# A change to a kernel

A Trainium2 kernel in raw Bass for eight cores. Each change is traced through the code before it is run; then its result is given, and at the end why.

## The inputs

From the reference program:

~~~python
D_MODEL = 1024
BATCH = 16
SEQ = 256
DEPTH = 2
DEC_BATCH = 4
DEC_SEQ = 2048
GRID_W = 64
N_DIR = 2
S5_WIDTH = D_MODEL // 2
S5_GROUP_CH = 16
S5_GROUPS = S5_WIDTH // S5_GROUP_CH
S5_STATE = 64
GLA_WIDTH = D_MODEL // 2
GLA_HEADS = 4
GLA_DV = GLA_WIDTH // GLA_HEADS
GLA_DK = GLA_DV // 2
GLA_KEY_WIDTH = GLA_HEADS * GLA_DK
GLA_GATE_RANK = 16
GLA_GATE_NORM = 16.0
GLA_CHUNK = 32
EPS = 1e-6
IN_WIDTHS = (S5_WIDTH, S5_WIDTH, GLA_KEY_WIDTH, GLA_KEY_WIDTH, GLA_WIDTH, GLA_WIDTH, GLA_GATE_RANK, D_MODEL, D_MODEL)
D_IN = sum(IN_WIDTHS)
def setup_inputs(seed: int = 0) -> dict:
    key = jax.random.key(seed)
    ks = jax.random.split(key, 32)
    nrm = lambda i, shape, s=1.0: s * jax.random.normal(ks[i], shape, jnp.float32)
    d = D_MODEL
    lam_im_base = math.pi * jnp.arange(S5_STATE, dtype=jnp.float32)
    return {
        'x_prompt': nrm(0, (BATCH, SEQ, d)),
        'x_sample': nrm(1, (DEC_BATCH, DEC_SEQ, d)),
        'c': nrm(2, (DEC_BATCH, d)),
        'state_s5_re': nrm(3, (DEC_BATCH, DEPTH, N_DIR, S5_GROUPS, S5_STATE), 0.3),
        'state_s5_im': nrm(4, (DEC_BATCH, DEPTH, N_DIR, S5_GROUPS, S5_STATE), 0.3),
        'state_gla': nrm(5, (DEC_BATCH, DEPTH, N_DIR, GLA_HEADS, GLA_DK, GLA_DV), 0.3),
        'c_ctx': nrm(6, (d,)),
        'norm_g': 1.0 + nrm(7, (DEPTH, d), 0.02),
        'w_mod': nrm(8, (DEPTH, d, 3 * d), d ** -0.5),
        'b_mod': nrm(9, (DEPTH, 3 * d), 0.02),
        'w_in': nrm(10, (DEPTH, d, D_IN), d ** -0.5),
        'gla_wg_up': nrm(11, (DEPTH, N_DIR, GLA_GATE_RANK, GLA_KEY_WIDTH), GLA_GATE_RANK ** -0.5),
        'gla_bg': nrm(12, (DEPTH, N_DIR, GLA_KEY_WIDTH), 0.1),
        'gla_norm_g': 1.0 + nrm(13, (DEPTH, GLA_WIDTH), 0.02),
        's5_lam_re': -0.5 + nrm(14, (DEPTH, N_DIR, S5_GROUPS, S5_STATE), 0.01),
        's5_lam_im': lam_im_base + nrm(15, (DEPTH, N_DIR, S5_GROUPS, S5_STATE), 0.01),
        's5_log_dt': jax.random.uniform(ks[16], (DEPTH, N_DIR, S5_GROUPS), jnp.float32,
                                        math.log(1e-3), math.log(1e-1)),
        's5_b_re': nrm(17, (DEPTH, S5_GROUPS, S5_STATE, S5_GROUP_CH), (2 * S5_GROUP_CH) ** -0.5),
        's5_b_im': nrm(18, (DEPTH, S5_GROUPS, S5_STATE, S5_GROUP_CH), (2 * S5_GROUP_CH) ** -0.5),
        's5_c_re': nrm(19, (DEPTH, S5_GROUPS, S5_GROUP_CH, S5_STATE), S5_STATE ** -0.5),
        's5_c_im': nrm(20, (DEPTH, S5_GROUPS, S5_GROUP_CH, S5_STATE), S5_STATE ** -0.5),
        's5_d': nrm(21, (DEPTH, S5_WIDTH)),
        'w_glu': nrm(22, (DEPTH, S5_WIDTH, S5_WIDTH), S5_WIDTH ** -0.5),
        'b_glu': nrm(23, (DEPTH, S5_WIDTH), 0.02),
        'w_pa': nrm(24, (DEPTH, S5_WIDTH, d), S5_WIDTH ** -0.5),
        'w_pb': nrm(25, (DEPTH, GLA_WIDTH, d), GLA_WIDTH ** -0.5),
        'w_o': nrm(26, (DEPTH, d, d), d ** -0.5),
        'final_norm_g': 1.0 + nrm(27, (d,), 0.02),
    }
~~~

## The kernel

This version passes the check below. Parts that the changes do not touch are left out, as marked.

~~~python
import math
import numpy as np
from contextlib import ExitStack
import concourse.bass as bass
import concourse.mybir as mybir
from concourse.bass_utils import run_bass_kernel_spmd
F32 = mybir.dt.float32
BF16 = mybir.dt.bfloat16
I32 = mybir.dt.int32
AF = mybir.ActivationFunctionType
ALU = mybir.AluOpType
AP = bass.AP
D = 1024
DIN = 4624
DEPTH = 2
NSEG = 8
T = NSEG * 256
NT = T // 128
NTT = T // 512
NR = T // 16
NK = 24
RING = 7
NROW = T // 64
NP = NROW + 64
MAGIC = 12582912.0
TWO_PI = 2.0 * math.pi
class Stream:
    def __init__(self, sem, name, step, known):
        self.sem, self.name, self.step, self.n = sem, name, step, 0
        self.known = known
        self.at = {}
    def inc(self, ins, *key):
        self.n += self.step
        self.at[key] = self.n
        ins.then_inc(self.sem, self.step)
        return ins
    def value(self, key):
        if key in self.at:
            return self.at[key]
        return self.known[self.name][key] if self.known is not None else 1
class Eng:
# ... lines 42 to 44 left out
    def wait_ge(self, st, *key):
        v = st.value(key)
        if self.seen.get(st.name, 0) < v:
            self.i.wait_ge(st.sem, v)
            self.seen[st.name] = v
    def on(self, ins, st, *key):
        v = st.value(key)
        if self.seen.get(st.name, 0) < v:
            ins._wait_ge(st.sem, v)
            self.seen[st.name] = v
        return ins
def build(known=None):
# ... lines 57 to 59 left out
    def stream(name, step=1):
        streams[name] = Stream(es.enter_context(nc.semaphore(name)), name, step, known)
        return streams[name]
    pe, act, dve, pool, sp = Eng(nc.tensor), Eng(nc.scalar), Eng(nc.vector), Eng(nc.gpsimd), Eng(nc.sync)
    def din(name, shape):
        return nc.dram_tensor(name, list(shape), F32, kind="ExternalInput")
    def dout(name, shape):
        return nc.dram_tensor(name, list(shape), F32, kind="ExternalOutput")
# ... lines 68 to 89 left out
    xs_d = nc.dram_tensor("xs_scr", [128, 8 * T], F32, kind="Internal")
    TB_Bt = [nc.dram_tensor("tb_bt%d" % l, [128, 16384], BF16, kind="Internal") for l in range(DEPTH)]
# ... lines 92 to 95 left out
    class Region:
        def __init__(self, start):
            self.top = start
        def __call__(self, name, cols, dt, parts=128):
            off = self.top
            self.top = off + (cols * size[dt] + 31) // 32 * 32
            return nc.alloc_sbuf_tensor_at(name, [parts, cols], dt, offset=off)
    def V(t, rowlen, off, dims, p0=0, np_=128):
        return AP(t, p0 * rowlen + off, [[rowlen, np_]] + [list(d) for d in dims])
# ... lines 105 to 107 left out
    WBF = [keep("wbf%d" % i, 2048, BF16) for i in range(RING)]
# ... lines 109 to 120 left out
    modv = keep("modv", 24, F32)
    gs = keep("gs", 8, F32)
    gate_l = keep("gate_l", 8, F32)
    fng = keep("fng", 8, F32)
# ... lines 125 to 127 left out
    vecs = [keep("vecs%d" % l, 44, F32) for l in range(DEPTH)]
    PH = keep.top
# ... lines 130 to 132 left out
    r = Region(PH)
    XT = [r("xt%d" % i, 8 * 512, F32) for i in range(2)]
    sq0 = r("sq0", 8 * 512, BF16)
    rstd0 = r("rstd0", 512, F32)
    rstmp0 = r("rstmp0", 512, F32)
# ... lines 138 to 142 left out
    pidx = r("pidx", 2 + NP, F32)
    freq = r("freq", 2, F32)
# ... lines 145 to 158 stand in the diff
            b = lambda n, c, dt: r(n + tag, c, dt)
            self.Tz = [b("Tz_m%d" % i, 3072, BF16) for i in range(2)]
# ... lines 161 to 164 left out
            self.Bc = b("Bc", 512, F32)
            self.Cc = b("Cc", 512, F32)
# ... lines 167 to 190 left out
    Bt = r("Bt", 16384, BF16)
# ... lines 192 to 214 left out
    nbg = r("nbg", 4, F32)
# ... lines 216 to 235 left out
    PS = [es.enter_context(nc.psum_tensor("ps%d" % i, [128, 512], F32)) for i in range(8)]
    PSB = [p.bitcast(BF16) for p in PS]
    def hTs(kt, t0, n):
        return hT[:, kt * T + t0: kt * T + t0 + n]
    s_const = stream("const")
# ... lines 241 to 247 stand in the diff
    s_pos = stream("pos")
    s_posa = stream("posa")
    s_xin = [stream("xin_%d" % i, 16) for i in range(2)]
    s_xadd = stream("xadd")
    s_xst = [stream("xst_%d" % i, 16) for i in range(2)]
    s_nsq = stream("nsq")
    s_nmm = stream("nmm")
    s_nrt = stream("nrt")
    s_nre = stream("nre")
    s_nx = stream("nx")
    s_hT = stream("hT_done")
# ... lines 259 to 266 left out
    s_tin = stream("tab_in", 16)
# ... lines 268 to 281 left out
    s_so = stream("s5_out", 16)
# ... lines 283 to 293 left out
    s_nbg = stream("nbg_v")
# ... lines 295 to 317 left out
    s_mm = stream("mg_mm")
    s_ma = stream("mg_a")
# ... lines 320 to 328 stand in the diff
    for b in range(12):
        wblk("mod", 0, b, w_mod_d, 8, b * 256, 256)
    for l in range(DEPTH):
# ... lines 332 to 343 left out
        for part, (wp, mcol) in enumerate(((w_pa_d, 2576), (w_pb_d, 3600))):
            for b in range(4):
                wblk("p%d" % part, l, b, wp, 4, b * 256, 256)
                wblk("m%d" % part, l, b, w_in_d, 8, mcol + b * 256, 256)
                if l + 1 < DEPTH:
                    k = part * 4 + b
                    for i in range(k * 12 // 8, (k + 1) * 12 // 8):
                        wblk("mod", l + 1, i, w_mod_d, 8, i * 256, 256)
        for b in range(4):
            wblk("wo", l, b, w_o_d, 8, b * 256, 256)
# ... lines 354 to 361 stand in the diff
        return w, kt, c0, n
    def w_view(name, l, i):
        w, kt, c0, n = w_shape(name, l, i)
        return WBF[ring[(name, l, i)] % RING][:, 0:kt * n].rearrange("p (k n) -> p k n", k=kt)
    def w_end(name, l, i):
        if name == "mod":
            return s_mod_mm, (l, i)
        if name == "u":
            return s_um, (l, 15)
        if name == "ga":
            return s_gam, (l, i * 2 + 1, NTT - 1)
        if name == "glu":
            return s_lm, (l, 3, NTT - 1)
        if name == "gl":
            return s_glm, (l, NTT - 1)
        if name in ("q", "k"):
            return s_qm, (l, i, name, NTT - 1)
        if name == "v":
# ... lines 380 to 385 stand in the diff
        while issued[0] <= order[(name, l, i)]:
# ... lines 387 to 404 stand in the diff
        if l == 1:
            pool.wait_ge(s_lgm, 0, 1, 1, NTT - 1)
        with nc.allow_non_contiguous_dma(reason="small"):
            s_wgu.inc(pool.i.dma_start(out=wgu.rearrange("r (d n) -> r d n", d=2), in_=wgu_d.ap()[l].rearrange("d r n -> r d n")), l)
    def pe_w(name, l, i):
        pe.wait_ge(s_win[ring[(name, l, i)] % RING], name, l, i)
        return w_view(name, l, i)
# ... lines 412 to 465 left out
        s_par.inc(s.dma_start(out=flags[:], in_=flags_d.ap()), "flags")
        s_par.inc(s.dma_start(out=condT[:], in_=cond_d.ap()), "cond")
        s_par.inc(s.dma_start(out=fng[:], in_=fng_d.ap()), "fng")
# ... lines 469 to 481 left out
    def sp_tab_in_store(l, b, i):
        jq, d, n = b // 2, b % 2, b * 2 + i
        sp.wait_ge(s_ta, l, "stg", b, i)
        dst = AP(TB_Bt[l], (jq * 4 + i * 2) * 1024 + d * 128, [[16384, 128], [256, 8], [1, 128]])
        s_tst[n % 2].inc(sp.i.dma_start(out=dst, in_=V(TAB[l].stg[n % 2], 1024, 0, [[128, 8], [1, 128]])), l, b, i)
    def sp_tab_gt_store(l, b):
        jq, d = b // 2, b % 2
        sp.wait_ge(s_tv, l, "GTc", b)
# ... lines 490 to 494 left out
    def tables_end(eng, l):
        for d in range(2):
            eng.wait_ge(s_tst[d], l, 7, d)
            eng.wait_ge(s_tgo[d], l, 6 + d)
            eng.wait_ge(s_tzo[d], l, 2 + d)
        eng.wait_ge(s_tao, l)
        eng.wait_ge(s_tp, l, "AA")
        eng.wait_ge(s_tm, l, "Z", 7, 1)
    def sp_x(tt):
        if tt >= 2:
            sp.wait_ge(s_hT, 0, tt - 2)
            sp.wait_ge(s_xst[tt % 2], tt - 2)
        src = V(x_d, 8 * T, tt * 512, [[T, 8], [1, 512]])
        s_xin[tt % 2].inc(sp.i.dma_start(out=V(XT[tt % 2], 4096, 0, [[512, 8], [1, 512]]), in_=src), tt)
    def sp_xs(tt):
        sp.wait_ge(s_xadd, tt)
        dst = V(xs_d, 8 * T, tt * 512, [[T, 8], [1, 512]])
        s_xst[tt % 2].inc(sp.i.dma_start(out=dst, in_=V(XT[tt % 2], 4096, 0, [[512, 8], [1, 512]])), tt)
    def sp_tables_in(l):
        s = sp.i
        tables_end(sp, l)
        if l == 0:
            sp.wait_ge(s_hT, 0, NTT - 1)
# ... lines 518 to 528 stand in the diff
    def sp_tables_in2(l):
        sp.wait_ge(s_xm, l, 15)
        for d in range(2):
            s_tin3.inc(sp.i.dma_start(out=GT[d][:], in_=TB_GT[l][d].ap()), l, 1 + d)
    def sp_s5_out(l):
        sp.wait_ge(s_cv, l, "end")
        s_so.inc(sp.i.dma_start(out=s5o_d.ap()[l], in_=E[1][:]), l)
# ... lines 536 to 543 left out
    def sp_gla_out(l, c, k, d):
        si = 2 * d + (k // 2) % 2
# ... lines 546 to 570 stand in the diff
        if b == 0 and l == 1:
            pe.wait_ge(s_lgv, 0, 1, 1, "KE")
            pe.wait_ge(s_ov, 0, 1, 1, NTT - 1)
        for oc in range(2):
            col = b * 2 + oc
            for kt in range(8):
# ... lines 577 to 588 stand in the diff
        pe.wait_ge(s_nsq, l, tt)
        for c in range(8):
            mm = pe.i.matmul(PS[bank][:], onesD[:], sq[:, c * 512:(c + 1) * 512], start=(c == 0), stop=(c == 7))
        s_nmm.inc(mm, l, tt)
    def act_norm_rt(l, tt, rs_tmp, rstd, bank):
        s_nrt.inc(act.on(act.i.activation(rs_tmp[:], PS[bank][:], AF.Ln, bias=eps_t[:, 0:1], scale=1.0), s_nmm, l, tt), l, tt)
        act.wait_ge(s_nrt, l, tt)
# ... lines 596 to 603 stand in the diff
        act.wait_ge(s_mod, l, "gs")
# ... lines 605 to 610 stand in the diff
    def dve_pos():
        dve.wait_ge(s_posa, "freq")
        for c in range(4):
            ins = dve.i.tensor_scalar(pang[:, c * NP:(c + 1) * NP], pidx[:, 2:2 + NP], freq[:, (c % 2):(c % 2) + 1],
                                      (c // 2) * (math.pi / 2), ALU.mult, ALU.add)
        s_pos.inc(ins, "ang")
# ... lines 617 to 620 left out
    def dve_range(st, key, t1, t2, ang):
        st.inc(dve.i.tensor_scalar(t1, ang, 1.0 / TWO_PI, MAGIC, ALU.mult, ALU.add), *key, 1)
        dve.wait_ge(st, *key, 1)
        st.inc(dve.i.tensor_scalar(t1, t1, -MAGIC, None, ALU.add), *key, 2)
        dve.wait_ge(st, *key, 2)
        st.inc(dve.i.scalar_tensor_tensor(t2, t1, -TWO_PI, ang, ALU.mult, ALU.add), *key, 3)
        dve.wait_ge(st, *key, 3)
        st.inc(dve.i.tensor_scalar(t2, t2, -math.pi, math.pi, ALU.max, ALU.min), *key)
    def dve_x(tt):
        xt = XT[tt % 2]
        dve.wait_ge(s_xin[tt % 2], tt)
        dve.wait_ge(s_pos, "pet")
        for h in range(2):
            xv = V(xt, 4096, h * 2048, [[512, 4], [64, 8], [1, 64]])
            if h == 0:
                pv = V(pet, 4 * NP, tt * 8, [[NP, 4], [1, 8], [0, 64]])
            else:
                pv = V(pet, 4 * NP, NROW, [[NP, 4], [0, 8], [1, 64]])
            ins = dve.i.tensor_tensor(xv, xv, pv, ALU.add)
        s_xadd.inc(ins, tt)
    def dve_tables(l):
# ... lines 642 to 650 left out
        for comp, dst in ((0, t.lrd), (1, t.th)):
            op(v.tensor_tensor(V(dst, 32, 0, [[16, 2], [1, 16]]), V(t.lam, 64, comp * 16, [[32, 2], [1, 16]]),
# ... lines 653 to 658 left out
            op(v.tensor_tensor(V(t.mag, W // 2, d * 384, [[NK, 16], [1, NK]]), V(t.lrd, 32, d * 16, [[1, 16], [0, NK]]), kb, ALU.mult), "mag", d)
# ... lines 660 to 672 stand in the diff
        half = [[16, 2], [1, 16]]
        w1, w2 = V(t.Ddg, 512, 0, half), V(t.Ddg, 512, 32, half)
        w3, den = V(t.Ddg, 512, 64, half), V(t.Ddg, 512, 96, half)
        op(v.tensor_scalar(w1, are, -1.0, None, ALU.add), "z1")
        op(v.tensor_tensor(den, lr, lr, ALU.mult), "z2")
        op(v.tensor_tensor(w2, li, li, ALU.mult), "z3")
        op(dve.on(v.tensor_tensor(den, den, w2, ALU.add), s_tv, l, "z3"), "z4")
# ... lines 680 to 682 left out
        op(dve.on(v.tensor_tensor(w2, w2, w3, ALU.add), s_tv, l, "z7"), "z8")
# ... lines 684 to 688 left out
        dve.wait_ge(s_tv, l, "zoh")
# ... lines 690 to 709 stand in the diff
            q = [[m, 4], [16, nk], [1, 16]]
# ... lines 711 to 717 stand in the diff
        def toeplitz(b, g2):
# ... lines 719 to 727 left out
            op(dve.on(v.tensor_tensor(tzv, V(t.Ddg, 512, 0, t128) if d == 0 else tzv, V(t.tz1, 512, 0, t128), ALU.add), s_tv, l, "tz1", b, g2), "tz", b, g2)
            dve.wait_ge(s_tv, l, "tz", b, g2)
        for b in range(9):
            for i in range(2):
                if b < 8:
                    d = b % 2
                    if b >= 2:
                        dve.wait_ge(s_tm, l, "Z", b - 2, 1)
                        if i == 1:
# ... lines 737 to 751 stand in the diff
            act.wait_ge(s_ov, 0, 1, 1, NTT - 1)
            act.wait_ge(s_om, 0, 1, 1, NTT - 1)
        s_ta.inc(act.on(act.i.activation(t.ldt[:], t.ldt[:], AF.Exp), s_par2[l], "all"), l, "dt")
        yield
# ... lines 756 to 758 left out
        yield
        yield
        for b in range(-1, 8):
            for i in range(2):
                if b >= 0:
                    jq, d, n = b // 2, b % 2, b * 2 + i
                    act.wait_ge(s_tm, l, "Bt", b, i)
                    if n >= 2:
                        act.wait_ge(s_tst[n % 2], l, (n - 2) // 2, i)
                    for comp in range(2):
                        ins = act.i.copy(V(t.stg[n % 2], 1024, comp * 64, [[256, 4], [128, 2], [1, 64]]), V(PSB[6], 1024, comp * 128, [[256, 4], [64, 2], [1, 64]]))
# ... lines 770 to 774 left out
    def pe_tables(l):
        t = TAB[l]
        for _ in range(3):
            yield
        for b in range(-1, 8):
            for i in range(2):
                if b >= 0:
                    d = b % 2
                    pe.wait_ge(s_tv, l, "BtT", b)
# ... lines 784 to 792 left out
                    pe.wait_ge(s_tv, l, "GTc", b)
                    pe.wait_ge(s_tv, l, "GTp", b)
# ... lines 795 to 807 left out
    def sp_tables(l):
        for _ in range(3):
            yield
        for b in range(-1, 8):
            for i in range(2):
# ... lines 813 to 818 left out
                yield
        sp_tab_tz_store(l, 3)
        sp.wait_ge(s_tp, l, "AA")
        s_tao.inc(sp.i.dma_start(out=TB_A[l].ap(), in_=TAB[l].AA[:]), l)
# ... lines 823 to 828 stand in the diff
    def pe_u(l):
        if l == 1:
# ... lines 831 to 837 stand in the diff
        wv = [pe_w("u", l, wb) for wb in range(2)]
        pe.wait_ge(s_hT, l, NTT - 1)
        for s in range(16):
            if s >= 8:
                pe.wait_ge(s_uea if s % 2 == 0 else s_uev, l, s - 8)
            for wb in range(2):
                for kt in range(8):
                    mm = pe.i.matmul(PS[s % 8][:, wb * 256:(wb + 1) * 256], V(hT, 8 * T, kt * T + s, [[16, 128]]), wv[wb][:, kt, :], start=(kt == 0), stop=(kt == 7))
# ... lines 846 to 854 left out
    def s5_space(eng, l):
# ... lines 856 to 862 stand in the diff
            tables_end(eng, 0)
            eng.wait_ge(s_tv, 0, "tz", 7, 1)
            eng.wait_ge(s_nx, 0, NTT - 1)
            for tt in range(NTT):
                eng.wait_ge(s_xst[tt % 2], tt)
            eng.wait_ge(s_hT, 0, NTT - 1)
# ... lines 869 to 880 left out
    def pe_x(l):
        pe.wait_ge(s_tin, l)
# ... lines 883 to 911 left out
    def dve_chain(l):
# ... lines 913 to 919 left out
        if l == 1:
            dve.wait_ge(s_so, 0)
# ... lines 922 to 961 left out
    def pe_ga(l):
        for q in range(16):
            oc, tt = q // 4, q % 4
            wv = pe_w("ga", l, oc // 2)
# ... lines 966 to 972 left out
    def act_ga(l, q):
        oc, tt = q // 4, q % 4
        act.wait_ge(s_gam, l, oc, tt)
# ... lines 976 to 1028 left out
    def pe_glu(l):
        wv = pe_w("glu", l, 0)
        pe.wait_ge(s_yte, l, 3, 1)
        for q in range(16):
            oc, tt = q // 4, q % 4
# ... lines 1034 to 1038 left out
    def act_glu(l):
        for q in range(16):
            oc, tt = q // 4, q % 4
            act.wait_ge(s_lm, l, oc, tt)
# ... lines 1043 to 1045 left out
    def dve_glu(l):
        for q in range(16):
            oc, tt = q // 4, q % 4
            o = oc * T + tt * 512
            sg_ = sgtA[q % 2]
            s_lv.inc(dve.on(dve.i.tensor_tensor(sg_[:], yT[:, o:o + 512], sg_[:], ALU.mult), s_la, l, oc, tt), l, "t", q)
            s_lv.inc(dve.on(dve.i.tensor_tensor(ya[:, o:o + 512], ya[:, o:o + 512], sg_[:], ALU.mult), s_lv, l, "t", q), l, oc, tt)
    def pe_gla_in(l):
        wv = pe_w("gl", l, 0)
        for tt in range(NTT):
            pe.wait_ge(s_la, l, 2 + tt // 4, tt % 4)
            for kt in range(8):
                mm = pe.i.matmul(PS[tt][0:16, :], wv[:, kt, :], hTs(kt, tt * 512, 512), start=(kt == 0), stop=(kt == 7))
            s_glm.inc(mm, l, tt)
    def act_gla_in(l):
        act.wait_ge(s_lv, l, 3, NTT - 1)
# ... lines 1062 to 1069 stand in the diff
            pe.wait_ge(s_oa, l, 0, 1, NTT - 1, "rt")
            pe.wait_ge(s_ov, l, 0, 1, NTT - 1)
        for which in ("q", "k"):
            wv = pe_w(which, l, c)
            for tt in range(NTT):
# ... lines 1075 to 1079 left out
                for kt in range(8):
                    mm = pe.i.matmul(PS[g][:], wv[:, kt, :], hTs(kt, tt * 512, 512), start=(kt == 0), stop=(kt == 7))
                s_qm.inc(mm, l, c, which, tt)
                g += 1
        wv = pe_w("v", l, c)
# ... lines 1085 to 1099 left out
        for tt in range(NTT):
            s_qe.inc(act.on(act.i.mul(QF[:, tt * 512:(tt + 1) * 512], PS[tt][:], 0.125), s_qm, l, c, "q", tt), l, c, "q", tt)
        for tt in range(NTT):
# ... lines 1103 to 1108 left out
        for tt in range(NTT):
# ... lines 1110 to 1124 left out
    def act_prep(l, c):
        a = act.i
        act.wait_ge(s_nbg, l)
# ... lines 1128 to 1136 left out
        for tt in range(NTT):
# ... lines 1138 to 1208 left out
                    s_sv.inc(dve.on(v.tensor_tensor(Tn[:], PS[b][:, 0:128], GEXT[d][:], ALU.add), s_gx[d], l, c), l, c, "T", k, d)
                else:
                    keep_ = EBF[d] if k % 2 == 0 else EBL[d]
                    s_sv.inc(dve.on(v.scalar_tensor_tensor(Tn[:], Tc[:], keep_[:, pv:pv + 1], PS[b][:, 0:128], ALU.mult, ALU.add), s_sv, l, c, "T", k - 1, d), l, c, "T", k, d)
# ... lines 1213 to 1256 left out
        for i, (h2, tt) in enumerate(items):
# ... lines 1258 to 1277 left out
        for i, (h2, tt) in enumerate(items):
# ... lines 1279 to 1300 left out
        for i, (h2, tt) in enumerate(items):
# ... lines 1302 to 1307 left out
    def pe_gb(l):
        pe.wait_ge(s_oa, l, 1, 1, NTT - 1, "rt")
        pe.wait_ge(s_ov, l, 1, 1, NTT - 1)
        for q in range(16):
            oc, tt = q // 4, q % 4
            wv = pe_w("gb", l, oc // 2)
# ... lines 1314 to 1319 left out
    def act_gb(l):
        for q in range(16):
            oc, tt = q // 4, q % 4
            act.wait_ge(s_gbm, l, oc, tt)
# ... lines 1324 to 1326 left out
    def dve_gb(l):
        for q in range(16):
            oc, tt = q // 4, q % 4
            o = oc * T + tt * 512
            s_gbv.inc(dve.on(dve.i.tensor_tensor(yb[:, o:o + 512], yb[:, o:o + 512], GBT[q % 2][:], ALU.mult), s_gba, l, oc, tt), l, oc, tt)
    MERGE = [(part, b, oc2, tt) for part in range(2) for b in range(4) for oc2 in range(2) for tt in range(NTT)]
# ... lines 1333 to 1335 left out
    def pe_merge(l):
        tab = pe_tables(1) if l == 0 else iter(())
        pe.wait_ge(s_gbv, l, 3, NTT - 1)
        pe.wait_ge(s_gba, l, 3, NTT - 1)
        for q, (part, b, oc2, tt) in enumerate(MERGE):
            wp, wm = pe_w("p%d" % part, l, b), pe_w("m%d" % part, l, b)
            if q >= 2:
                pe.wait_ge(s_mv, l, *MERGE[q - 2])
            src = ya if part == 0 else yb
            b1, b2 = PS[(q % 2) * 2], PS[(q % 2) * 2 + 1]
            for kt in range(8):
                pe.i.matmul(b1[:], wm[:, kt, oc2 * 128:(oc2 + 1) * 128], hTs(kt, tt * 512, 512), start=(kt == 0), stop=(kt == 7))
            for kt in range(4):
                mm = pe.i.matmul(b2[:], wp[:, kt, oc2 * 128:(oc2 + 1) * 128], src[:, kt * T + tt * 512: kt * T + (tt + 1) * 512], start=(kt == 0), stop=(kt == 3))
            s_mm.inc(mm, l, part, b, oc2, tt)
            if l == 0:
                if q % 3 == 0:
                    step(tab)
                if (oc2, tt) == (1, NTT - 1):
                    for i in mod_of(part, b):
                        pe_mod(1, i)
        drain(tab)
    def act_merge(l):
# ... lines 1359 to 1445 stand in the diff
        pool_wgu(0)
        pool_tables(0)
        for l in range(DEPTH):
# ... lines 1449 to 1452 left out
            pool_w("wo", l, 3)
    def prog_sp():
        sp_params()
# ... lines 1456 to 1465 stand in the diff
            tab = sp_tables(1) if l == 0 else iter(())
            sp_tables_in2(l)
            sp_s5_out(l)
            sp_gext(l, 0)
            for c in range(2):
                for k in range(1, NT, 2):
                    for d in range(2):
                        sp_gla_out(l, c, k, d)
                if c == 0:
# ... lines 1475 to 1489 stand in the diff
                for k in range(1, NT, 2):
                    for d in range(2):
# ... lines 1492 to 1504 stand in the diff
            pe_x(l)
            pe_ga(l)
# ... lines 1507 to 1517 left out
    def prog_act():
        act.wait_ge(s_const, "all")
        act.wait_ge(s_par, "all")
        s_scond.inc(act.i.activation(scond[:], condT[:], AF.Silu))
# ... lines 1522 to 1535 stand in the diff
            act_x(l)
            act_chain(l)
# ... lines 1538 to 1547 left out
            act_wo(l)
    def prog_dve():
# ... lines 1550 to 1564 stand in the diff
            dve_x_ev(l)
            dve_chain(l)
# ... lines 1567 to 1583 left out
def make_core_inputs(inputs, core):
# ... lines 1585 to 1606 left out
    if is_sample:
        for comp, key in enumerate(("state_s5_re", "state_s5_im")):
            st = np.asarray(inputs[key][b], f)
            st = st.reshape(DEPTH, 2, 16, 2, 64)
            st = st.transpose(0, 3, 4, 1, 2).reshape(DEPTH, 128, 2, 16)
# ... lines 1612 to 1665 left out
~~~

## The check

Each version is built for the chip and then run in the instruction-level simulator with its race detector on. The run must end, and the outputs must be finite and agree with the reference within bounds. A version can fail by a data race, a semaphore race, a deadlock, NaN or inf, wrong values, a read of memory that it has not written, or a refusal by the build. The simulator fills memory that was never written with NaN and refuses most reads of bytes that still belong to an earlier tile.

## Change 1, to the kernel above

~~~diff
--- before.py
+++ after.py
@@ -145,14 +145,16 @@
     tab0_start = r.top
     r = Region(ya_r.top)
     mg = r("mg", 8 * T, BF16)
-    sg = r("sg", 512, F32)
+    SG = [r("sg%d" % i, 512, F32) for i in range(2)]
     tAb = r("tAb", 512, F32)
     tab1_start = r.top
-    wo = r("wo", 8192, BF16)
-    XO = [r("xo%d" % i, 8 * 512, F32) for i in range(2)]
+    XO = [None] + [r("xo%d" % i, 8 * 512, F32) for i in range(1, NTT)]
     sq1 = r("sq1", 8 * 512, BF16)
     rstd1 = r("rstd1", 512, F32)
     rstmp1 = r("rstmp1", 512, F32)
+    r = Region(PH)
+    XO[0] = r("xo0", 8 * 512, F32)
+    XN = r("xn", 8 * 512, F32)
     class Tab:
         def __init__(self, start, tag):
             r = Region(start)
@@ -241,7 +243,6 @@
     s_par = stream("par", 16)
     s_par2 = [stream("par2_%d" % l, 16) for l in range(DEPTH)]
     s_win = [stream("win_%d" % i, 16) for i in range(RING)]
-    s_wo = [stream("wo_in%d" % i, 16) for i in range(4)]
     s_scond = stream("scond")
     s_mod_mm = stream("mod_mm")
     s_mod = stream("mod")
@@ -320,9 +321,8 @@
     s_mv = stream("mg_v")
     s_wom = stream("wo_mm")
     s_wov = stream("wo_v")
-    s_xo = [stream("xo_in%d" % i, 16) for i in range(2)]
-    s_xos = [stream("xo_st%d" % i, 16) for i in range(2)]
-    s_fin = stream("fin_a")
+    s_xo = [stream("xo_in%d" % i, 16) for i in range(NTT)]
+    s_xos = [stream("xo_st%d" % i, 16) for i in range(NTT)]
     blocks = []
     def wblk(name, l, i, w, kt, c0, n):
         blocks.append((name, l, i, w, kt, c0, n))
@@ -354,8 +354,7 @@
     order = {(n, l, i): wi for wi, (n, l, i, *_) in enumerate(blocks)}
     ring = {}
     for key in order:
-        if key[0] != "wo":
-            ring[key] = len(ring)
+        ring[key] = len(ring)
     ring_key = {v: k for k, v in ring.items()}
     def w_shape(name, l, i):
         _, _, _, w, kt, c0, n = blocks[order[(name, l, i)]]
@@ -380,6 +379,8 @@
             return s_qm, (l, i, "v", NT - 1)
         if name == "gb":
             return s_gbm, (l, i * 2 + 1, NTT - 1)
+        if name == "wo":
+            return s_wom, (l, NTT - 1, i * 2 + 1)
         return s_mm, (l, int(name[1]), i, 1, NTT - 1)
     issued = [0]
     def pool_w(name, l, i):
@@ -387,18 +388,11 @@
             nm, ll, ii, w, kt, c0, n = blocks[issued[0]]
             issued[0] += 1
             src = w.ap()[ll][:, c0:c0 + n].rearrange("(k p) n -> p k n", p=128)
-            if nm == "wo":
-                if ii == 0:
-                    pool.wait_ge(s_mm, ll, 1, 3, 1, NTT - 1)
-                    if ll == 0:
-                        tables_end(pool, 1)
-                dst, st = V(wo, 8192, ii * 256, [[1024, 8], [1, 256]]), s_wo[ii]
-            else:
-                rj = ring[(nm, ll, ii)]
-                if rj >= RING:
-                    used, key = w_end(*ring_key[rj - RING])
-                    pool.wait_ge(used, *key)
-                dst, st = WBF[rj % RING][:, 0:kt * n].rearrange("p (k n) -> p k n", k=kt), s_win[rj % RING]
+            rj = ring[(nm, ll, ii)]
+            if rj >= RING:
+                used, key = w_end(*ring_key[rj - RING])
+                pool.wait_ge(used, *key)
+            dst, st = WBF[rj % RING][:, 0:kt * n].rearrange("p (k n) -> p k n", k=kt), s_win[rj % RING]
             with nc.allow_non_contiguous_dma(reason="weight block"):
                 st.inc(pool.i.dma_start(out=dst, in_=src), nm, ll, ii)
     def pool_wgu(l):
@@ -518,11 +512,12 @@
             for tt in range(NTT):
                 sp.wait_ge(s_xst[tt % 2], tt)
         else:
+            sp.wait_ge(s_wom, 0, NTT - 1, 7)
             sp.wait_ge(s_hT, 1, NTT - 1)
-            sp.wait_ge(s_wom, 0, NTT - 1, 7)
+        s_tin.inc(s.dma_start(out=Bt[:], in_=TB_Bt[l].ap()), l)
+        if l == 1:
             for tt in range(NTT):
-                sp.wait_ge(s_xos[tt % 2], 0, tt)
-        s_tin.inc(s.dma_start(out=Bt[:], in_=TB_Bt[l].ap()), l)
+                sp.wait_ge(s_xos[tt], 0, tt)
         s_tin2.inc(s.dma_start(out=AAs[:], in_=TB_A[l].ap()), l, 0)
         s_tin2.inc(s.dma_start(out=EX[:], in_=s5ext_d.ap()[l]), l)
         s_tin3.inc(s.dma_start(out=Tz[:], in_=TB_Tz[l].ap()), l, 0)
@@ -546,25 +541,28 @@
         sp.wait_ge(s_gp, l, c, k, d)
         s_so2[si].inc(sp.i.dma_start(out=glao_d.ap()[l, k // 2, d, c], in_=SX[si][:]), l, c, k, d)
     def sp_xo(l, tt):
-        if tt >= 2:
-            sp.wait_ge(s_xos[tt % 2], l, tt - 2)
-            if l == 0:
-                sp.wait_ge(s_hT, 1, tt - 2)
-        elif l == 0:
-            sp.wait_ge(s_xst[tt], NTT - 2 + tt)
-            tables_end(sp, 1)
+        if l == 0:
+            if tt == 0:
+                for q in range(NTT):
+                    sp.wait_ge(s_xst[q % 2], q)
+            else:
+                tables_end(sp, 1)
+        else:
+            sp.wait_ge(s_xos[tt], 0, tt)
+        if tt == 0:
+            sp.wait_ge(s_mm, l, 0, 3, 1, NTT - 1)
         else:
             sp.wait_ge(s_mm, l, 1, 0, 0, 0)
         src = V(xs_d, 8 * T, tt * 512, [[T, 8], [1, 512]])
-        s_xo[tt % 2].inc(sp.i.dma_start(out=V(XO[tt % 2], 4096, 0, [[512, 8], [1, 512]]), in_=src), l, tt)
+        s_xo[tt].inc(sp.i.dma_start(out=V(XO[tt], 4096, 0, [[512, 8], [1, 512]]), in_=src), l, tt)
     def sp_xos(l, tt):
         last = l == DEPTH - 1
         if last:
-            sp.wait_ge(s_fin, l, tt)
+            sp.wait_ge(s_nx, l + 1, tt)
         else:
             sp.wait_ge(s_wov, l, tt, 7)
         dst = V(y_d if last else xs_d, 8 * T, tt * 512, [[T, 8], [1, 512]])
-        s_xos[tt % 2].inc(sp.i.dma_start(out=dst, in_=V(XO[tt % 2], 4096, 0, [[512, 8], [1, 512]])), l, tt)
+        s_xos[tt].inc(sp.i.dma_start(out=dst, in_=V(XO[tt], 4096, 0, [[512, 8], [1, 512]])), l, tt)
     def pe_mod(l, b):
         wv = pe_w("mod", l, b)
         pe.wait_ge(s_scond)
@@ -577,12 +575,14 @@
                 mm = pe.i.matmul(PS[7][:, col:col + 1], wv[:, kt, oc * 128:(oc + 1) * 128], scond[:, kt:kt + 1], start=(kt == 0), stop=(kt == 7))
         s_mod_mm.inc(mm, l, b)
     def dve_mod(l):
-        dve.wait_ge(s_mod_mm, l, 11)
+        dve.wait_ge(s_mod_mm, l, 7 if l == 0 else 11)
         dve.wait_ge(s_par, "all")
         if l == 1:
             dve.wait_ge(s_hT, 0, NTT - 1)
-        s_mod.inc(dve.i.tensor_tensor(modv[:], PS[7][:, 0:24], vecs[l][:, 0:24], ALU.add), l, "mod")
+        s_mod.inc(dve.i.tensor_tensor(modv[:, 0:16], PS[7][:, 0:16], vecs[l][:, 0:16], ALU.add), l, "mod")
         s_mod.inc(dve.on(dve.i.scalar_tensor_tensor(gs[:], modv[:, 8:16], 1.0, vecs[l][:, 24:32], ALU.add, ALU.mult), s_mod, l, "mod"), l, "gs")
+    def dve_mod_gate(l):
+        s_mod.inc(dve.on(dve.i.tensor_tensor(modv[:, 16:24], PS[7][:, 16:24], vecs[l][:, 16:24], ALU.add), s_mod_mm, l, 11), l, "gate")
     def act_norm_sq(l, tt, xt, sq):
         s_nsq.inc(act.i.activation(sq[:], xt[:], AF.Square), l, tt)
     def pe_norm(l, tt, sq, bank):
@@ -596,8 +596,8 @@
         if tt >= 1:
             act.wait_ge(s_nx, l, tt - 1)
         s_nre.inc(act.i.activation(rstd[:], rs_tmp[:], AF.Exp, scale=-0.5), l, tt)
-    def dve_norm(l, tt, xt, rstd):
-        s_nx.inc(dve.on(dve.i.tensor_tensor(V(xt, 4096, 0, [[512, 8], [1, 512]]), V(xt, 4096, 0, [[512, 8], [1, 512]]),
+    def dve_norm(l, tt, xt, rstd, out):
+        s_nx.inc(dve.on(dve.i.tensor_tensor(V(out, 4096, 0, [[512, 8], [1, 512]]), V(xt, 4096, 0, [[512, 8], [1, 512]]),
                                      V(rstd, 512, 0, [[0, 8], [1, 512]]), ALU.mult), s_nre, l, tt), l, tt)
     def act_norm_out(l, tt, xt):
         act.wait_ge(s_nx, l, tt)
@@ -605,6 +605,8 @@
         for c in range(8):
             ins = act.i.activation(hTs(c, tt * 512, 512), xt[:, c * 512:(c + 1) * 512], AF.Identity, bias=modv[:, c:c + 1], scale=gs[:, c:c + 1])
         s_hT.inc(ins, l, tt)
+    FRONT = [("x", 0), ("x", 1), ("S", 2), ("pm", 0), ("n", 0), ("n", 1), ("S", 4), ("mod", 0), ("h", 0), ("h", 1), ("S", 3), ("x", 2), ("x", 3), ("S", 1),
+             ("n", 2), ("n", 3), ("h", 2), ("h", 3), ("S", 20), ("gate", 0)]
     def act_pos():
         s_posa.inc(act.on(act.i.activation(freq[:], pidx[:, 0:2], AF.Exp, scale=-math.log(10000.0) / 256.0), s_const, "pidx"), "freq")
         s_posa.inc(act.on(act.i.activation(pet[:], pt2[:], AF.Sin), s_pos, "rr"), "sin")
@@ -660,13 +662,13 @@
         op(dve.on(v.tensor_scalar(V(t.ang, W, 384, [[768, 2], [1, 384]]), V(t.ang, W, 0, [[768, 2], [1, 384]]), math.pi / 2, None, ALU.add), s_tv, l, "mag", 1), "ang2")
         dve.wait_ge(s_tv, l, "ang2")
         dve_range(s_tv, (l, "rr"), t.tA[:], t.tB[:], t.ang[:])
-        yield
+        yield "slot"
         dve.wait_ge(s_ta, l, "sc")
         for comp in range(2):
             op(v.tensor_tensor(V(t.apw, W, comp * 384, [[768, 2], [1, 384]]), V(t.sc, W, (1 - comp) * 384, [[768, 2], [1, 384]]),
                                V(t.mag, W // 2, 0, [[384, 2], [1, 384]]), ALU.mult), "apw" if comp else "apw0")
         dve.wait_ge(s_tv, l, "apw")
-        yield
+        yield "slot"
         two = [[32, 2], [1, 16]]
         lr, li = V(t.lam, 64, 0, two), V(t.lam, 64, 16, two)
         are, aim = V(t.apw, W, 8, [[768, 2], [NK, 16]]), V(t.apw, W, 384 + 8, [[768, 2], [NK, 16]])
@@ -690,20 +692,24 @@
         def cmul(key, o_re, o_im, a_re, a_im, b_re, b_im, q1, q2, neg):
             op(v.tensor_tensor(q1, a_re, b_re, ALU.mult), *key, 1)
             op(v.tensor_tensor(q2, a_im, b_im, ALU.mult), *key, 2)
+            yield
             op(dve.on(v.tensor_tensor(o_re, q1, q2, ALU.subtract), s_tv, l, *key, 2), *key, 3)
             op(dve.on(v.tensor_tensor(q1, a_re, b_im, ALU.mult), s_tv, l, *key, 3), *key, 4)
+            yield
             op(v.tensor_tensor(q2, a_im, b_re, ALU.mult), *key, 5)
             if neg:
                 op(dve.on(v.scalar_tensor_tensor(o_im, q1, -1.0, q2, ALU.mult, ALU.subtract), s_tv, l, *key, 5), *key)
             else:
                 op(dve.on(v.tensor_tensor(o_im, q1, q2, ALU.add), s_tv, l, *key, 5), *key)
             dve.wait_ge(s_tv, l, *key)
+            yield
         for d in range(2):
             sq16 = [[16, 16], [1, 16]]
-            cmul(("bbar", d), V(t.bbar, 1024, d * 512, sq16), V(t.bbar, 1024, d * 512 + 256, sq16),
+            for _ in cmul(("bbar", d), V(t.bbar, 1024, d * 512, sq16), V(t.bbar, 1024, d * 512 + 256, sq16),
                  V(t.zoh, 64, d * 32, [[1, 16], [0, 16]]), V(t.zoh, 64, d * 32 + 16, [[1, 16], [0, 16]]),
-                 V(t.Bc, 512, 0, sq16), V(t.Bc, 512, 256, sq16), V(t.p1, 1024, 0, sq16), V(t.p2, 1024, 0, sq16), False)
-        yield
+                 V(t.Bc, 512, 0, sq16), V(t.Bc, 512, 256, sq16), V(t.p1, 1024, 0, sq16), V(t.p2, 1024, 0, sq16), False):
+                pass
+        yield "slot"
         def table(name, b, dst, nk, k0, ks, src, srl, soff, neg):
             jq, d = b // 2, b % 2
             m = nk * 16
@@ -711,7 +717,7 @@
             a = [[NK, 4], [ks, nk], [0, 16]]
             c = [[16, 4], [0, nk], [1, 16]]
             o = [[2 * m, 4], [16, nk], [1, 16]]
-            cmul((name, b), V(dst, 8 * m, 0, o), V(dst, 8 * m, m, o),
+            yield from cmul((name, b), V(dst, 8 * m, 0, o), V(dst, 8 * m, m, o),
                  V(t.apw, W, d * 768 + jq * 4 * NK + 7 + k0, a), V(t.apw, W, d * 768 + 384 + jq * 4 * NK + 7 + k0, a),
                  V(src, srl, soff + jq * 64, c), V(src, srl, soff + 256 + jq * 64, c),
                  V(t.p1, 1024, 0, q), V(t.p2, 1024, 0, q), neg)
@@ -737,15 +743,15 @@
                             dve.wait_ge(s_tgo[d], l, b - 2)
                     if i == 0:
                         k0, ks = (15, -1) if d == 0 else (0, 1)
-                        table("BtT", b, t.BtT[d], 16, k0, ks, t.bbar, 1024, d * 512, False)
+                        yield from table("BtT", b, t.BtT[d], 16, k0, ks, t.bbar, 1024, d * 512, False)
+                        k0, ks = (-7, 1) if d == 0 else (0, -1)
+                        yield from table("GTp", b, t.GTp[d], 8, k0, ks, t.Cc, 512, 0, True)
                     else:
                         k0, ks = (1, 1) if d == 0 else (16, -1)
-                        table("GTc", b, t.GTc[d], 16, k0, ks, t.Cc, 512, 0, True)
-                        k0, ks = (-7, 1) if d == 0 else (0, -1)
-                        table("GTp", b, t.GTp[d], 8, k0, ks, t.Cc, 512, 0, True)
+                        yield from table("GTc", b, t.GTc[d], 16, k0, ks, t.Cc, 512, 0, True)
                 if b >= 1:
                     toeplitz(b - 1, i)
-                yield
+                yield "slot"
     def act_tables(l):
         t = TAB[l]
         if l == 1:
@@ -823,6 +829,10 @@
     def step(gen, n=1):
         for _ in range(n):
             next(gen, None)
+    def slots(gen, n=1):
+        for _ in range(n):
+            while next(gen, "slot") != "slot":
+                pass
     def drain(gen):
         for _ in gen:
             pass
@@ -831,7 +841,7 @@
             pe.wait_ge(s_nrt, 1, NTT - 1)
             pe.wait_ge(s_wov, 0, NTT - 1, 7)
         else:
-            pe.wait_ge(s_mod, 0, "gs")
+            pe.wait_ge(s_mod, 0, "gate")
             pe.wait_ge(s_tv, 0, "tz", 7, 1)
             pe.wait_ge(s_ta, 0, "off", 7, 1)
             pe.wait_ge(s_nrt, 0, NTT - 1)
@@ -856,7 +866,7 @@
         if l == 1:
             eng.wait_ge(s_wom, 0, NTT - 1, 7)
             for tt in range(NTT):
-                eng.wait_ge(s_xos[tt % 2], 0, tt)
+                eng.wait_ge(s_xos[tt], 0, tt)
             eng.wait_ge(s_nx, 1, NTT - 1)
             eng.wait_ge(s_hT, 1, NTT - 1)
         else:
@@ -1062,8 +1072,7 @@
         for tt in range(NTT):
             s_gle.inc(act.on(act.i.copy(GL[0:16, tt * 512:(tt + 1) * 512], PS[tt][0:16, :]), s_glm, l, tt), l, tt)
     def dve_gla_in(l):
-        dve.wait_ge(s_so, l)
-        s_nbg.inc(dve.i.tensor_scalar(nbg[:], vecs[l][:, 36:40], -1.0, None, ALU.mult), l)
+        s_nbg.inc(dve.on(dve.i.tensor_scalar(nbg[:], vecs[l][:, 36:40], -1.0, None, ALU.mult), s_so, l), l)
     def pe_qkv(l, c):
         g = 0
         if c == 1:
@@ -1359,87 +1368,88 @@
         tab = act_tables(1) if l == 0 else iter(())
         for q, (part, b, oc2, tt) in enumerate(MERGE):
             act.wait_ge(s_mm, l, part, b, oc2, tt)
-            if q >= 1:
-                act.wait_ge(s_mv, l, *MERGE[q - 1])
-            s_ma.inc(act.i.activation(sg[:], PS[(q % 2) * 2][:], AF.Sigmoid), l, part, b, oc2, tt)
+            if q >= 2:
+                act.wait_ge(s_mv, l, *MERGE[q - 2])
+            s_ma.inc(act.i.activation(SG[q % 2][:], PS[(q % 2) * 2][:], AF.Sigmoid), l, part, b, oc2, tt)
             if l == 0:
                 if q % 3 == 0:
                     step(tab)
         drain(tab)
     def dve_merge(l):
         tab = dve_tables(1) if l == 0 else iter(())
-        if l == 0:
-            dve.wait_ge(s_hT, 0, NTT - 1)
-        s_mv.inc(dve.i.tensor_copy(gate_l[:], modv[:, 16:24]), l, "gate")
+        s_mv.inc(dve.on(dve.i.tensor_copy(gate_l[:], modv[:, 16:24]), s_mod, l, "gate"), l, "gate")
         dve.wait_ge(s_mv, l, "gate")
         for q, (part, b, oc2, tt) in enumerate(MERGE):
             ps2 = PS[(q % 2) * 2 + 1]
             o = (b * 2 + oc2) * T + tt * 512
-            dve.wait_ge(s_ma, l, part, b, oc2, tt)
             if part == 0:
-                s_mv.inc(dve.i.tensor_tensor(mg[:, o:o + 512], sg[:], ps2[:], ALU.mult), l, part, b, oc2, tt)
+                s_mv.inc(dve.on(dve.i.tensor_tensor(mg[:, o:o + 512], SG[q % 2][:], ps2[:], ALU.mult), s_ma, l, part, b, oc2, tt), l, part, b, oc2, tt)
             else:
                 if q > 32:
                     dve.wait_ge(s_mv, l, "add", q - 1)
-                s_mv.inc(dve.i.tensor_tensor(tAb[:], sg[:], ps2[:], ALU.mult), l, part, b, oc2, tt)
+                s_mv.inc(dve.on(dve.i.tensor_tensor(tAb[:], SG[q % 2][:], ps2[:], ALU.mult), s_ma, l, part, b, oc2, tt), l, part, b, oc2, tt)
                 s_mv.inc(dve.on(dve.i.tensor_tensor(mg[:, o:o + 512], mg[:, o:o + 512], tAb[:], ALU.add), s_mv, l, part, b, oc2, tt), l, "add", q)
-            if l == 0 and q % 3 == 0:
-                step(tab)
+            if l == 0:
+                if q % 3 == 0:
+                    whole = False
+                for _ in range(3 if q % 3 < 2 else 20):
+                    if not whole:
+                        whole = next(tab, "slot") == "slot"
         drain(tab)
         if l == 0:
             dve_mod(1)
+            dve_mod_gate(1)
     def pe_wo(l):
         if l == 0:
             pe.wait_ge(s_tv, 1, "tz", 7, 1)
             pe.wait_ge(s_ta, 1, "off", 7, 1)
+        wv = [pe_w("wo", l, b) for b in range(4)]
         for tt in range(NTT + 1):
             if tt < NTT:
                 for oc in range(8):
                     q = tt * 8 + oc
-                    pe.wait_ge(s_wo[oc // 2], "wo", l, oc // 2)
                     if q >= 6:
                         pe.wait_ge(s_wov, l, (q - 6) // 8, (q - 6) % 8)
                     else:
                         pe.wait_ge(s_mv, l, "add", 63)
                     for kt in range(8):
-                        mm = pe.i.matmul(PS[q % 6][:], wo[:, kt * 1024 + oc * 128: kt * 1024 + (oc + 1) * 128], mg[:, kt * T + tt * 512: kt * T + (tt + 1) * 512], start=(kt == 0), stop=(kt == 7))
+                        mm = pe.i.matmul(PS[q % 6][:], wv[oc // 2][:, kt, (oc % 2) * 128:(oc % 2 + 1) * 128], mg[:, kt * T + tt * 512: kt * T + (tt + 1) * 512], start=(kt == 0), stop=(kt == 7))
                     s_wom.inc(mm, l, tt, oc)
             if tt >= 1:
                 if tt >= 3:
                     pe.wait_ge(s_nrt, l + 1, tt - 3)
                 elif l == 0:
-                    pe.wait_ge(s_mod, 1, "mod")
+                    pe.wait_ge(s_mod, 1, "gate")
                 pe_norm(l + 1, tt - 1, sq1, 6 + (tt - 1) % 2)
     def dve_wo(l):
         for tt in range(NTT + 1):
             if tt < NTT:
-                xo = XO[tt % 2]
-                dve.wait_ge(s_xo[tt % 2], l, tt)
+                xo = XO[tt]
+                dve.wait_ge(s_xo[tt], l, tt)
                 for oc in range(8):
                     q = tt * 8 + oc
-                    dve.wait_ge(s_wom, l, tt, oc)
                     xs = xo[:, oc * 512:(oc + 1) * 512]
-                    s_wov.inc(dve.i.scalar_tensor_tensor(xs, PS[q % 6][:], gate_l[:, oc:oc + 1], xs, ALU.mult, ALU.add), l, tt, oc)
+                    s_wov.inc(dve.on(dve.i.scalar_tensor_tensor(xs, PS[q % 6][:], gate_l[:, oc:oc + 1], xs, ALU.mult, ALU.add), s_wom, l, tt, oc), l, tt, oc)
             if tt >= 1:
-                if l == 0:
-                    dve.wait_ge(s_xos[(tt - 1) % 2], l, tt - 1)
-                dve_norm(l + 1, tt - 1, XO[(tt - 1) % 2], rstd1)
+                if l < DEPTH - 1:
+                    if tt >= 2:
+                        dve.wait_ge(s_hT, l + 1, tt - 2)
+                    dve_norm(l + 1, tt - 1, XO[tt - 1], rstd1, XN)
+                else:
+                    dve.wait_ge(s_nre, l + 1, tt - 1)
+                    for c in range(8):
+                        xs = XO[tt - 1][:, c * 512:(c + 1) * 512]
+                        ins = dve.i.scalar_tensor_tensor(xs, xs, fng[:, c:c + 1], rstd1[:], ALU.mult, ALU.mult)
+                    s_nx.inc(ins, l + 1, tt - 1)
     def act_wo(l):
         for tt in range(NTT):
-            xo = XO[tt % 2]
             act.wait_ge(s_wov, l, tt, 7)
             if tt >= 1:
                 act.wait_ge(s_nmm, l + 1, tt - 1)
-            act_norm_sq(l + 1, tt, xo, sq1)
+            act_norm_sq(l + 1, tt, XO[tt], sq1)
             act_norm_rt(l + 1, tt, rstmp1, rstd1, 6 + tt % 2)
             if l < DEPTH - 1:
-                act_norm_out(l + 1, tt, xo)
-            else:
-                act.wait_ge(s_nx, l + 1, tt)
-                for c in range(8):
-                    xs = xo[:, c * 512:(c + 1) * 512]
-                    ins = act.i.activation(xs, xs, AF.Copy, scale=fng[:, c:c + 1])
-                s_fin.inc(ins, l, tt)
+                act_norm_out(l + 1, tt, XN)
     def prog_pool():
         pool_consts()
         pool_w("mod", 0, 7)
@@ -1456,10 +1466,14 @@
         sp_x(0)
         sp_x(1)
         tab = sp_tables(0)
-        for tt in range(NTT):
-            sp_xs(tt)
-            if tt >= 1 and tt + 1 < NTT:
-                sp_x(tt + 1)
+        step(tab, 3)
+        for what, n in FRONT:
+            if what == "x":
+                sp_xs(n)
+            elif what == "h" and n + 2 < NTT:
+                sp_x(n + 2)
+            elif what == "S":
+                step(tab, n)
         drain(tab)
         for l in range(DEPTH):
             sp_tables_in(l)
@@ -1475,15 +1489,17 @@
                     sp_gext(l, 1)
             if l == 0:
                 sp_tab_params(1)
+                step(tab, 12)
+                sp_xo(l, 0)
                 drain(tab)
-            sp_xo(l, 0)
-            sp_xo(l, 1)
+            else:
+                sp_xo(l, 0)
+            for tt in range(1, NTT):
+                sp_xo(l, tt)
             for tt in range(NTT):
                 sp_xos(l, tt)
-                if tt + 2 < NTT:
-                    sp_xo(l, tt + 2)
         for tt in range(NTT):
-            sp.wait_ge(s_xos[tt % 2], DEPTH - 1, tt)
+            sp.wait_ge(s_xos[tt], DEPTH - 1, tt)
         for l in range(DEPTH):
             sp.wait_ge(s_so, l)
             for c in range(2):
@@ -1492,13 +1508,25 @@
                         sp.wait_ge(s_so2[2 * d + (k // 2) % 2], l, c, k, d)
     def prog_pe():
         pe.wait_ge(s_const, "all")
-        for b in range(12):
-            pe_mod(0, b)
         tab = pe_tables(0)
-        for tt in range(NTT):
-            if tt >= 2:
-                pe.wait_ge(s_nrt, 0, tt - 2)
-            pe_norm(0, tt, sq0, 2 + tt % 2)
+        step(tab, 3)
+        for what, n in FRONT:
+            if what == "pm":
+                for b in range(4):
+                    pe_mod(0, b)
+            elif what == "mod":
+                for b in range(4, 8):
+                    pe_mod(0, b)
+            elif what == "gate":
+                pe.wait_ge(s_mod, 0, "gs")
+                for b in range(8, 12):
+                    pe_mod(0, b)
+            elif what == "n":
+                if n >= 2:
+                    pe.wait_ge(s_nrt, 0, n - 2)
+                pe_norm(0, n, sq0, 2 + n % 2)
+            elif what == "S":
+                step(tab, n)
         drain(tab)
         for l in range(DEPTH):
             pe_u(l)
@@ -1522,14 +1550,17 @@
         act_pos()
         tab = act_tables(0)
         step(tab, 3)
-        for tt in range(NTT):
-            xt = XT[tt % 2]
-            act.wait_ge(s_xadd, tt)
-            if tt >= 1:
-                act.wait_ge(s_nmm, 0, tt - 1)
-            act_norm_sq(0, tt, xt, sq0)
-            act_norm_rt(0, tt, rstmp0, rstd0, 2 + tt % 2)
-            act_norm_out(0, tt, xt)
+        for what, n in FRONT:
+            if what == "n":
+                act.wait_ge(s_xadd, n)
+                if n >= 1:
+                    act.wait_ge(s_nmm, 0, n - 1)
+                act_norm_sq(0, n, XT[n % 2], sq0)
+                act_norm_rt(0, n, rstmp0, rstd0, 2 + n % 2)
+            elif what == "h":
+                act_norm_out(0, n, XT[n % 2])
+            elif what == "S":
+                step(tab, n)
         drain(tab)
         for l in range(DEPTH):
             act_u(l)
@@ -1550,15 +1581,19 @@
         dve.wait_ge(s_const, "all")
         dve_pos()
         tab = dve_tables(0)
-        step(tab, 3)
-        dve_x(0)
-        dve_x(1)
-        dve_mod(0)
-        for tt in range(NTT):
-            dve.wait_ge(s_xst[tt % 2], tt)
-            dve_norm(0, tt, XT[tt % 2], rstd0)
-            if tt + 2 < NTT:
-                dve_x(tt + 2)
+        slots(tab, 3)
+        for what, n in FRONT:
+            if what == "x":
+                dve_x(n)
+            elif what == "mod":
+                dve_mod(0)
+            elif what == "gate":
+                dve_mod_gate(0)
+            elif what == "n":
+                dve.wait_ge(s_xst[n % 2], n)
+                dve_norm(0, n, XT[n % 2], rstd0, XT[n % 2])
+            elif what == "S":
+                slots(tab, n)
         drain(tab)
         for l in range(DEPTH):
             dve_u(l)
~~~

### Trace

1. Hunks in order.
 - Memory: `sg` becomes `SG[0..1]`, `wo` goes, `XO` grows to four, `XO[0]` and `XN` sit at `PH`.
 - Semaphores: `s_wo` and `s_fin` go; `s_xo` and `s_xos` become one per tile.
 - Weights: wo joins the WBF ring, and `w_end` gets a wo case.
 - `sp_tables_in`: the Bt load moves ahead of the `s_xos` waits. `sp_xo` and `sp_xos`: new waits.
 - `dve_mod` splits into columns 0:16 and `dve_mod_gate` for 16:24. `dve_norm` gets `out`.
 - `FRONT` interleaves layer-0 norm and tables. `cmul` yields; `GTp` moves to i=0; `slots` is added.
 - `dve_gla_in`: the wait goes onto the instruction.
 - Merge: two SG buffers, finer table stepping. Output phase: XN, final scale on VectorE.

2. Wo in the ring: one block is 8*256 = 2048 bf16, exactly a WBF slot. Is a slot still in use? For l=0 the blocks ahead of wo0 are p1b2, m1b2, mod9, p1b3, m1b3, mod10, mod11. So wo0 waits for p1b2 and wo3 for p1b3. All are consumed in `pe_merge`, before `pe_wo`. The four blocks, required together, do not depend on `s_wom`, so no cycle. Later blocks wait on `s_wom, (l, NTT-1, i*2+1)`, the last matmul using wo block i (oc = 2i+1). It closes.

3. XO[0] at PH: 8*512*4 = 16384 bytes. `ya` covers 4*T bf16 = 16384 bytes. The new wait `s_mm, l, 0, 3, 1, NTT-1` is merge q=31, the last reader of `ya`; this matches a ya-at-PH, yb-next layout, with XN on yb. The declaration of `ya_r` is left out. XN is first written after `s_nre`, which follows `s_wom`, hence every merge matmul. Its reuse is guarded by `dve.wait_ge(s_hT, l + 1, tt - 2)`: at tt=2 that is hT(1,0), the reader of the first XN.

4. DRAM `xs_d`: for l=0, `sp_xo(0,0)` waits all four `s_xst`; later tiles follow in SP order. For l=1, each tile waits `s_xos[tt], 0, tt`. Reads therefore follow the completed writes. Each semaphore has one DMA per layer: values 16, then 32, with the first awaited before the second is issued.

5. Bt early at l=1: Bt is 32768 bytes, mg is 8*T*2 = 32768. If Bt lies at `ya_r.top`, its bytes are mg's, and `s_wom, 0, NTT-1, 7` covers mg's last read. If Bt lay at PH it would meet XO[0]'s store in flight. The Region before Bt is left out; the sizes and the chosen wait favour mg.

6. `dve_norm` without the old `s_xos` wait: out is now XN, so XO is only read while its store reads it. At the last layer XO is overwritten in place, but the store waits `s_nx, l + 1, tt`. The increment is on c=7 of eight VectorE instructions; the Trainium skill's PSUM page calls that queue strict FIFO. ACT's Square precedes through `s_nre`.

7. sq1, rstd1, rstmp1 lie at tab1_start+49152 up to +61440. Before, `s_xo(0,0)` carried `tables_end(sp, 1)`, so ACT's first Square was ordered after the table stores. Now XO[0]'s load lacks it. `pe_wo(0)` waits "tz" 7,1 and "off" 7,1, closing VectorE, ScalarE and PE table use but not the last DMA stores of stg, GTc, Tz_m and AA, nor the "AA" work of Pool. Do those lie in that window? Tz_m is at 0..12288, under XO[1], whose load still waits `tables_end`. The places of stg, GTc, AA and apw are in left-out lines. This stays the most exposed access.

8. Merge: ACT's SG[q%2] write waits `s_mv` of q-2, the multiply that read it. q=0 and 1 write fresh buffers after `s_mm`, itself behind gbv and gba. PSUM banks (q%2)*2 and +1 are rewritten only after `s_mv` q-2, which follows ACT's read through `s_ma`.

9. Table stepping in merge: DVE may finish slot k only at q=3k+2, while PE does slot k at q=3k. Can PE need a DVE result of slot k? PE's loop starts at b=-1, so slot index 2(b+1)+i uses BtT, GTc and GTp of DVE index at most 2b+1. It is earlier by at least one slot: for k=4, PE does b=1 and needs DVE slots 2 and 3, complete by q=11; PE reaches slot 4 after q=12. DVE's toeplitz needs Z of PE's equal slot, issued at q=3k. The longest DVE slot has six yields plus the slot yield, seven calls; 3+3+20 suffice. 21 slots fit in q=0..62, and `drain` closes the rest.

10. cmul split: p1 and p2 are shared, but yields only admit merge work and no other cmul. Key 2 guards the subtract, key 3 the q1 rewrite, key 5 the final operation. GTp at i=0 lies after `s_tm "Z", b-2, 1`, taken for both i, so the old reader is done. PE waiting GTc then GTp now finds the second already satisfied.

11. FRONT: the S counts 2+4+3+1+20 exceed the 18 loop slots and are equal on each queue. PE n0 needs ACT's square, which needs x0; ACT n1 needs DVE n0; SP fetches tile 2 after hT(0,0), which needs `mod`. Each points backwards in the same list. Pool issues mod block 7 only after mod 0, which PE does after S2; slots 0 and 1 print no Pool wait. Norm banks are 2 and 3, mod bank 7; tables already run beside banks 0..3 and 7 in the merge.

12. Bank 7: DVE reads columns 0:16 after mod 7, and PE writes 16:24 only after `s_mod, 0, "gs"`. `pe_u` waits "gate". For l=1, `pe_norm` waits "gate" before banks 6 and 7. This separates TensorE write from VectorE read, the collision that the Trainium skill's PSUM page describes.

13. SBUF: SG adds 2048 bytes; three XO replace wo plus two, 49152 both times. `dve_gla_in` keeps its order, since a wait on the instruction holds VectorE's FIFO.

14. Forecast: no printed line shows a fault. The riskiest access is ACT's first sq1 write without `tables_end`; only `pe_wo`'s "tz" and "off" waits stand there, closing the compute users. A race would need a stored table buffer or Pool's operand in that window. A pass is expected, with a data race next.

Verdict before the run: it passes the check (chance of passing: 64 in 100).

### Result

The version failed with a data race.

~~~text
RaceCondition: Single-core race (core 0)
WRITE(sq1_93) without proper synchronization with prior op READ(GTc1_1_154) that updates tab_go1 to 128, but this WRITE only waited on tab_go1 >= 112. The prior op is SDMA packets on HWDGE queue of SP (qSPDynamicHW) engines 0,1,2,3,4,5,6,7,8,9,10,11,12,13,14,15 (#120 on engine 0).
Prior Instruction I-13487 :  SP DMACopy out=[dt.bfloat16@tb_gt1_1_set+6144:[[8192, 128], [1, 2048]]] in=[dt.bfloat16@GTc1_1_154_set:[[2048, 128], [1, 2048]]] queue=qSPDynamicHW mode=Copy oob_is_err=True cce_op=AluOpType.bypass single_packet=False ant_dge_precooked=True  update:S[tab_go1]+=16
Current Instruction I-3753 : ACT Activation out=[dt.bfloat16@sq1_93_set:[[4096, 128], [1, 4096]]] in=[dt.float32@xo0_96_set:[[4096, 128], [1, 4096]], 0, 1, 0] func=ActivationFunctionType.Square  update:S[nsq]++1
~~~

## Trying a fix

Steps 7 and 14 found it: `act_wo(0)` writes `sq1` while SP's last `GTc1_1` store still reads. Its `tab_go1` count 128 is store (1, 7); 112 is store (1, 5). ACT can itself await `tables_end`, so that `XO[0]`'s load stays early.

~~~diff
--- before.py
+++ after.py
@@ -1447,4 +1447,6 @@
             if tt >= 1:
                 act.wait_ge(s_nmm, l + 1, tt - 1)
+            elif l == 0:
+                tables_end(act, 1)
             act_norm_sq(l + 1, tt, XO[tt], sq1)
             act_norm_rt(l + 1, tt, rstmp1, rstd1, 6 + tt % 2)
~~~

ACT's first `sq1` write now follows every layer-1 table store, and `rstmp1` and `rstd1` follow in ACT's order. No cycle appears: SP drains its tables after `sp_xo(0, 0)`, which needs only merge work, and no table store needs `act_wo`. No memory or count changes. The remaining risk is a hidden race of the early `Bt` load with `XO[0]`'s store, if the left-out region start places them together; the sizes favour `mg`. Chance of passing: 80 in 100.

The patched version passed the check.

The run confirms that awaiting `tables_end` on ScalarE cures the reported race; the patched version was not run on a chip. The first `Square` now awaits all of the layer-1 table stores, not only that of `GTc1_1`. "needs only merge work" is too narrow, since `sp_xo(0, 0)` also waits `s_xst`. The worry over `Bt` guessed at left-out lines; the pass reports no race there but does not show the layout.

## Why change 1 failed

A buffer that a DMA reads may be rewritten by a compute engine only once that engine knows the read complete, for which that DMA's full count serves; the end of the compute work on it is not enough. The Trainium skill's DMA page says that only the full count shows the data landed, so on a chip the store could pick up `sq1` bytes. Whether it does was not tried on a chip. Besides SP's wait, Pool's `wo` load carried a second `tables_end(pool, 1)`.

The trace in hindsight. Step 7 reached the exact pair, then let it go: "The places of stg, GTc, AA and apw are in left-out lines. This stays the most exposed access." Step 14 named the condition rightly, "a stored table buffer" in that window, but forecast a pass though step 7 had found nothing to exclude it.

The printed code argued otherwise. The removed code put `tables_end` before the output phase on two queues, and `pe_wo` names only "tz" and "off". The left-out offsets decide whether a stored buffer lies under `sq1`, and the message shows that `GTc1_1` does.

Step 9 also miscounted, without harm to its conclusion: it left out the three steps before the table loop, so PE's `b=1`, `i=0` slot is k=7 at q=21, and the DVE slots it names are k=5 and 6, complete by q=20. The window itself, +49152 to +61440, recounts correctly: 8192 for `sq1` and 2048 each for `rstd1` and `rstmp1`.

To carry over. When a change moves a load ahead of a wait such as `tables_end`, or drops the wait that a load carried, list every later writer on any engine that inherited that wait through the load, and check each overlaid buffer's outgoing DMA for its full semaphore count.
